# A change to a kernel

A Trainium2 kernel in Tile for eight cores. Each change is traced through the code before it is run; then its result is given, and at the end why.

## The inputs

From the reference program:

~~~python
D_MODEL = 2048
BATCH = 1
SEQ = 256
DEPTH = 1
GRID_W = 64
CTX_LEN = 256
NA_HEADS = 8
NA_HEAD_DIM = 128
NA_WIDTH = NA_HEADS * NA_HEAD_DIM
NA_KH_MAX = 8
NA_KW = 16
FT_GROUPS = 4
FT_GROUP_DIM = 128
FT_WIDTH = FT_GROUPS * FT_GROUP_DIM
POOL_WINDOWS = (2, 4, 8, 16)
POOL_GROUP_DIM = 128
POOL_WIDTH = len(POOL_WINDOWS) * POOL_GROUP_DIM
SC_WIDTH = 512
SC_CONV = 3
N_BRANCH = 4
IN_WIDTH = 3 * NA_WIDTH + FT_WIDTH + POOL_WIDTH + 3 * SC_WIDTH
D_FF = 256 * math.ceil(8 * D_MODEL / (3 * 256))
N_MOD = 6
RMS_EPS = 1e-6
kernel_name = 'hybrid_natten_fnet_pool_shortconv_dit'
_drawn_inputs = setup_float32
def setup_float32(seed: int = 0) -> dict:
    key = jax.random.key(0)
    ks = jax.random.split(key, 32)
    f32 = jnp.float32
    L = DEPTH
    D = D_MODEL
    def nrm(k, shape, scale):
        return jax.random.normal(k, shape, f32) * scale
    return {
        'x': nrm(ks[0], (BATCH, SEQ, D), 1.0),
        'c': nrm(ks[1], (BATCH, D), 1.0),
        'ctx': nrm(ks[2], (BATCH, CTX_LEN, D), 1.0),
        'c_ctx': nrm(ks[3], (D,), 1.0),
        'w_mod': nrm(ks[4], (L, D, N_MOD * D), D ** -0.5),
        'b_mod': nrm(ks[5], (L, N_MOD * D), 0.01),
        'norm1_w': 1.0 + nrm(ks[6], (L, D), 0.05),
        'w_in': nrm(ks[7], (L, D, IN_WIDTH), D ** -0.5),
        'q_norm_w': 1.0 + nrm(ks[8], (L, NA_HEAD_DIM), 0.05),
        'k_norm_w': 1.0 + nrm(ks[9], (L, NA_HEAD_DIM), 0.05),
        'rpb': nrm(ks[10], (L, NA_HEADS, 2 * NA_KH_MAX - 1, 2 * NA_KW - 1), 0.5),
        'w_pool': nrm(ks[11], (L, len(POOL_WINDOWS), POOL_GROUP_DIM, POOL_GROUP_DIM), POOL_GROUP_DIM ** -0.5),
        'pool_scale': 1.0 + nrm(ks[12], (L, POOL_WIDTH), 0.05),
        'conv_w': nrm(ks[13], (L, SC_CONV, SC_WIDTH), SC_CONV ** -0.5),
        'w_gate': nrm(ks[14], (L, N_BRANCH, D, D), D ** -0.5),
        'w_pa': nrm(ks[15], (L, NA_WIDTH, D), NA_WIDTH ** -0.5),
        'w_pb': nrm(ks[16], (L, FT_WIDTH, D), FT_WIDTH ** -0.5),
        'w_pc': nrm(ks[17], (L, POOL_WIDTH, D), POOL_WIDTH ** -0.5),
        'w_pd': nrm(ks[18], (L, SC_WIDTH, D), SC_WIDTH ** -0.5),
        'w_o': nrm(ks[19], (L, D, D), D ** -0.5),
        'norm2_w': 1.0 + nrm(ks[20], (L, D), 0.05),
        'w_ffn_gate': nrm(ks[21], (L, D, D_FF), D ** -0.5),
        'w_ffn_up': nrm(ks[22], (L, D, D_FF), D ** -0.5),
        'w_ffn_down': nrm(ks[23], (L, D_FF, D), D_FF ** -0.5),
    }
def setup_float32(seed=0):
    import zlib
    import numpy as np
    out = dict(_drawn_inputs(seed))
    spreads = {}
    factors = {'ctx': 2.671,
     'b_mod': 2.836,
     'q_norm_w': 8.0,
     'k_norm_w': 8.0,
     'rpb': 5.824,
     'pool_scale': 4.224,
     'norm2_w': 2.701}
    for name, (base, spread) in spreads.items():
        noise = np.random.default_rng([zlib.crc32(name.encode()), seed]).standard_normal(out[name].shape)
        drawn = base * np.exp(spread * noise) if base else spread * noise
        out[name] = jnp.asarray(drawn.astype(out[name].dtype))
    for name, factor in factors.items():
        out[name] = (out[name] * factor).astype(out[name].dtype)
    return out
def setup_inputs():
    return {k: jnp.asarray(v).astype(jnp.bfloat16) for k, v in setup_float32(0).items()}
~~~

## The kernel

This version passes the check below.

~~~python
import math
from contextlib import ExitStack
import ml_dtypes
import numpy as np
import concourse.bass as bass
from concourse import mybir
BF = mybir.dt.bfloat16
F32 = mybir.dt.float32
ALU = mybir.AluOpType
ACT = mybir.ActivationFunctionType
AXL = mybir.AxisListType
ALL = ("core_a", "core_b", "hbm")
G8 = [list(range(8))]
EPS = 1e-6
NEG = -30000.0
LEAD = 2.4
def input_shard_spec():
    return {
        "ctx": (None, ALL, None),
        "rpb": (None, ALL, None, None),
        "conv_w": (None, None, ALL),
        "w_gate": (None, None, None, ALL),
        "w_pa": (None, None, ALL),
        "w_pb": (None, None, ALL),
        "w_pc": (None, None, ALL),
        "w_pd": (None, None, ALL),
        "w_o": (None, None, ALL),
        "norm2_w": (None, ALL),
        "w_ffn_gate": (None, None, ALL),
        "w_ffn_up": (None, None, ALL),
        "w_ffn_down": (None, None, ALL),
    }
def _tables():
    L, C = 256, 128
    l = np.arange(L)
    c = np.arange(C)
    ang_l = 2 * np.pi * ((l[:, None] * l[None, :]) % L) / L
    ang_c = 2 * np.pi * ((c[:, None] * c[None, :]) % C) / C
    a1 = np.zeros((8, L, L))
    a2 = np.zeros((8, L, L))
    b1 = np.zeros((8, C, C))
    b2 = np.zeros((8, C, C))
    flags = np.zeros((8, 128, 2), np.float32)
    for r in range(4):
        a1[r] = np.cos(ang_l) / 16.0
        a2[r] = np.sin(ang_l) / 16.0
        b1[r] = np.cos(ang_c) / math.sqrt(C)
        b2[r] = -np.sin(ang_c) / math.sqrt(C)
        flags[r, :, 1] = 1.0
    for g, w in enumerate((2, 4, 8, 16)):
        m = np.zeros((L, L))
        for p in range(L):
            lo, hi = max(p - w // 2, 0), min(p - w // 2 + w, L)
            m[p, lo:hi] = 1.0 / (hi - lo)
            m[p, p] -= 1.0
        a1[4 + g] = m.T
        flags[4 + g, :, 0] = 1.0
    j = np.arange(64)
    cs = np.clip(j - 8, 0, 48)
    mask = np.where((j[None, :] >= cs[:, None]) & (j[None, :] < cs[:, None] + 16), 0.0, NEG)
    mask = np.concatenate([mask, mask], 0)
    bf = ml_dtypes.bfloat16
    ta = np.stack([a1, a2], 1).reshape(8, 2, 2, 128, L).transpose(0, 3, 1, 2, 4).reshape(8, 128, 1024)
    tb = np.stack([b1, b2], 1).transpose(0, 2, 1, 3).reshape(8, 128, 256)
    packed = np.concatenate([ta, tb, np.broadcast_to(mask, (8, 128, 64)), flags], 2)
    return dict(t_all=packed.astype(bf), t_id=np.eye(128).astype(bf))
def kernel(tc, ins, outs):
    nc = tc.nc
    v, s, g, te, sy = nc.vector, nc.scalar, nc.gpsimd, nc.tensor, nc.sync
    out = outs[0]
    tab = {k: nc.inline_tensor(a, name=k) for k, a in _tables().items()}
    scratch = nc.dram_tensor("rpb_scratch", [7, 64, 128], BF)
    def kp(ap, p=128):
        return ap.rearrange("(k p) c -> p k c", p=p)
    es = ExitStack()
    P = es.enter_context(tc.sbuf_pool(name="persist", bufs=1))
    PS = es.enter_context(tc.psum_pool(name="ps", bufs=1))
    def acc(name, shape, dt=F32):
        return PS.tile(shape, dt, name=name, tag="acc", bufs=4)
    def wk(name, shape, dt=F32):
        return PS.tile(shape, dt, name=name, tag="wk", bufs=4)
    U = P.tile([128, 10256], BF, name="U")
    V = P.tile([128, 4096], BF, name="V")
    m1g = P.tile([128, 8, 8], F32, name="m1g")
    W = P.tile([128, 4096], BF, name="W")
    brF = W[:, 0:2048].rearrange("p (r f) -> p r f", r=8)
    brH = W[:, 2048:4096].rearrange("p (r f) -> p r f", r=8)
    xg2 = [U[:, 4096:6160].rearrange("p (r f) -> p r f", r=8), U[:, 6160:8208].rearrange("p (r f) -> p r f", r=8)]
    brC = P.tile([64, 8, 256], BF, name="brC")
    brC2 = P.tile([128, 4, 256], BF, name="brC2")
    yg = [U[:, i * 2048:(i + 1) * 2048].rearrange("p (r f) -> p r f", r=8) for i in range(2)]
    ssg = P.tile([8, 256], F32, name="ssg")
    actm, actm2 = brC, brC2
    xg = U[:, 0:4096].rearrange("p (r f) -> p r f", r=8)
    cg = U[:, 4096:8192].rearrange("p (r f) -> p r f", r=8)
    actg = [z[:, i * 2048:(i + 1) * 2048].rearrange("p (r f) -> p r f", r=8) for z in (U, W) for i in range(2)]
    actl = [U[:, 8208 + i * 1024:9232 + i * 1024].rearrange("p (r f) -> p r f", r=8) for i in range(2)]
    hT = V[:].rearrange("p (k t) -> p k t", k=16)
    fin = V[:].rearrange("p (t r f) -> p t r f", t=2, r=8)
    R1 = P.tile([128, 22528], BF, name="R1")
    R2 = P.tile([128, 16384], BF, name="R2")
    R3 = P.tile([128, 16384], BF, name="R3")
    win = R1[:, 0:11264].rearrange("p (k c) -> p k c", k=16)
    hcT = R1[:, 11264:15360].rearrange("p (k t) -> p k t", k=16)
    xr = R1[0:64, 15360:17408]
    xn = R1[0:64, 17408:19456]
    xs = R1[:, 19456:19968].rearrange("p (k t) -> p k t", k=16)
    cs_ = R1[:, 19968:20480].rearrange("p (k t) -> p k t", k=16)
    tabs = R1[:, 20480:21826]
    tA = tabs[:, 0:1024].rearrange("p (w t l) -> p w t l", w=2, t=2)
    tB = tabs[:, 1024:1280].rearrange("p (w c) -> p w c", w=2)
    msk = tabs[:, 1280:1344]
    flgb = tabs[:, 1344:1346]
    wgu = R1[:].rearrange("p (k c) -> p k c", k=16)
    wg = R2[:].rearrange("p (i k c) -> p i k c", i=4, k=16)
    wd = R2[:, 0:10240].rearrange("p (r j c) -> p r j c", r=8, j=5)
    wdm = R2[:, 10240:11264].rearrange("p (q c) -> p q c", q=4)
    wm = [R3[:, o:o + 4096].rearrange("p (k c) -> p k c", k=16) for o in (0, 4096, 8192, 12288, 0, 4096)]
    wp = P.tile([128, 20, 256], BF, name="wp")
    wo = P.tile([128, 16, 256], BF, name="wo")
    ident = P.tile([128, 128], BF, name="ident")
    identf = P.tile([128, 128], F32, name="identf")
    early_cm = tc.sbuf_pool(name="early", bufs=1)
    E = early_cm.__enter__()
    es.enter_context(tc.manual_schedule())
    cc = es.enter_context(tc.collective(
        replica_groups=G8,
        shared_outs=[U[:], V[:], W[:], m1g[:], brC[:], ssg[:]],
        sems=22,
    ))
    nsem = [0]
    def send(dst, src, repeat=None, rearrange=None):
        sem = cc.sems[nsem[0]]
        nsem[0] += 1
        inc = cc.remote_dma_broadcast_einops(dst, src, remote_sem=sem, repeat=repeat, rearrange=rearrange)
        cc.wait_inc(sem, inc, acquire=[dst])
    stream = []
    SYNC = mybir.DependencyInfo(mybir.DependencyClass.Sync, mybir.DependencyReason.DATA)
    def load(eng, dst, src, cost):
        ins_ = eng.dma_start(out=dst, in_=src)
        behind = 0.0
        for prev, c_ in reversed(stream):
            if behind >= LEAD:
                tc.add_manual_dep(ins_.ins, prev.ins.name, SYNC, reason="stream")
                break
            behind += c_
        stream.append((ins_, cost))
    c4 = E.tile([32, 128], BF, name="c4")
    s.dma_start(out=c4[0:16, :], in_=ins["c"][0].rearrange("(k p) -> k p", p=128))
    s.dma_start(out=c4[16:32, :], in_=ins["c_ctx"].rearrange("(k p) -> k p", p=128))
    s.dma_start(out=xr[32:64, :], in_=ins["ctx"][0])
    pid = sy.partition_id()
    sy.dma_start(out=xr[0:32, :], in_=ins["x"][0, bass.ds(pid * 32, 32), :])
    def load_mod(m):
        for k in range(0, 16, 4):
            load(sy, wm[m][:, k:k + 4], kp(ins["w_mod"][0, k * 128:(k + 4) * 128, bass.ds(pid * 256 + m * 2048, 256)]), 0.79)
    load_mod(0)
    load_mod(1)
    rows = E.tile([28, 128], BF, name="rows")
    for i in range(2):
        sy.dma_start(out=rows[i * 6:i * 6 + 6, :],
                     in_=ins["b_mod"][0].rearrange("(m z) -> m z", m=6)[:, bass.ds(pid * 256 + i * 128, 128)])
    mh = P.tile([128, 8], F32, name="mh")
    g.memset(mh[:], -0.5)
    g.dma_start(out=ident[:], in_=tab["t_id"][:, :])
    g.dma_start(out=rows[12:28, :], in_=ins["norm1_w"][0].rearrange("(k p) -> k p", p=128))
    pad = E.tile([7, 128], BF, name="pad")
    g.memset(pad[:], 0.0)
    g.dma_start(out=pad[:, 48:79], in_=ins["rpb"][0, 0, 4:11, :])
    nw = E.tile([4, 128], BF, name="nw")
    cwr = E.tile([3, 64], BF, name="cwr")
    g.dma_start(out=nw[0:1, :], in_=ins["q_norm_w"][:, :])
    g.dma_start(out=nw[1:2, :], in_=ins["k_norm_w"][:, :])
    g.dma_start(out=nw[2:4, :], in_=ins["norm2_w"][0].rearrange("(k p) -> k p", p=128))
    g.dma_start(out=cwr[:], in_=ins["conv_w"][0])
    uT = E.tile([64, 258], BF, name="uT")
    g.memset(uT[:], 0.0)
    ones = P.tile([128, 1], BF, name="ones")
    g.memset(ones[:], 1.0)
    onesf = P.tile([8, 1], F32, name="onesf")
    g.memset(onesf[:], 1.0)
    wpl = E.tile([128, 128], BF, name="wpl")
    psr = E.tile([1, 128], BF, name="psr")
    xo = E.tile([128, 2, 256], BF, name="xo")
    for k in range(16):
        src = ins["w_in"][0, k * 128:(k + 1) * 128]
        load(sy, win[:, k, 0:512].rearrange("p (j c) -> p j c", j=4),
             src[:, 0:4096].rearrange("p (j c) -> p j c", j=4)[:, :, bass.ds(pid * 128, 128)], 0.73)
        load(sy, win[:, k, 512:704].rearrange("p (j c) -> p j c", j=3),
             src[:, 4096:5632].rearrange("p (j c) -> p j c", j=3)[:, :, bass.ds(pid * 64, 64)], 0.27)
    BR = (1, 2, 0, 3)
    for i in BR:
        for k in range(0, 16, 4):
            load(sy, wg[:, i, k:k + 4], kp(ins["w_gate"][0, i, k * 128:(k + 4) * 128]), 0.79)
        if i == 1:
            sy.dma_start(out=tabs, in_=tab["t_all"][bass.ds(pid, 1)].rearrange("o p c -> p (o c)"))
            sy.dma_start(out=wpl[:], in_=ins["w_pool"][0, bass.ds(pid % 4, 1)].rearrange("o p c -> p (o c)"))
            sy.dma_start(out=psr[:], in_=ins["pool_scale"][:, bass.ds((pid % 4) * 128, 128)])
        if i == 3:
            sy.dma_start(out=xo[:], in_=ins["x"][0, :, bass.ds(pid * 256, 256)].rearrange("(t p) c -> p t c", p=128))
    load(sy, wp[:, 8:12], kp(ins["w_pb"][0]), 0.79)
    load(sy, wp[:, 12:16], kp(ins["w_pc"][0]), 0.79)
    for k in range(0, 8, 4):
        load(sy, wp[:, k:k + 4], kp(ins["w_pa"][0, k * 128:(k + 4) * 128]), 0.79)
    load(sy, wp[:, 16:20], kp(ins["w_pd"][0]), 0.79)
    th4 = E.tile([32, 128], F32, name="th4")
    s.activation(th4[:], c4[:], ACT.Tanh, scale=0.5)
    sl4 = E.tile([32, 128], BF, name="sl4")
    v.scalar_tensor_tensor(sl4[:], th4[:], 1.0, c4[:], ALU.add, ALU.mult)
    pc = wk("pc", [128, 32], BF)
    te.transpose(pc[:], sl4[:], ident[0:32, 0:32])
    sT = P.tile([128, 2, 16], BF, name="sT")
    v.tensor_scalar(sT[:].rearrange("p v k -> p (v k)"), pc[:], 0.5, None, ALU.mult)
    ssq = E.tile([64, 2], F32, name="ssq")
    s.activation(xn[:, 0:1024], xr[:, 0:1024], ACT.Square, scale=1.0 / math.sqrt(2048.0), accum_out=ssq[:, 0:1])
    v.tensor_tensor_reduce(xn[:, 1024:2048], xr[:, 1024:2048], xr[:, 1024:2048], 1.0 / 2048.0, 0.0, ALU.mult, ALU.add, ssq[:, 1:2])
    rs = E.tile([64, 1], F32, name="rs")
    v.scalar_tensor_tensor(rs[:], ssq[:, 0:1], EPS, ssq[:, 1:2], ALU.add, ALU.add)
    g.tensor_tensor(rs[:], rs[:], mh[0:64, 0:1], ALU.pow)
    v.tensor_scalar(xn[:, 0:1024], xr[:, 0:1024], rs[:], None, ALU.mult)
    s.activation(xn[:, 1024:2048], xr[:, 1024:2048], ACT.Identity, scale=rs[:])
    for h in range(2):
        pxt = wk(f"pxt{h}", [128, 8, 64], BF)
        for k in range(8):
            te.transpose(pxt[:, k, :], xn[:, (h * 8 + k) * 128:(h * 8 + k + 1) * 128], ident[0:64, 0:64])
        v.tensor_copy(xs[:, h * 8:h * 8 + 8], pxt[:, :, 0:32])
        s.copy(cs_[:, h * 8:h * 8 + 8], pxt[:, :, 32:64])
    send(xg, xs.rearrange("p k t -> p (k t)"), repeat="R p f -> S p R f")
    prow = wk("prow", [128, 28], BF)
    te.transpose(prow[:], rows[:], ident[0:28, 0:28])
    bT = P.tile([128, 2, 6], F32, name="bT")
    v.tensor_copy(bT[:].rearrange("p i m -> p (i m)"), prow[:, 0:12])
    n1T = E.tile([128, 16], F32, name="n1T")
    v.tensor_copy(n1T[:], prow[:, 12:28])
    def mod_mm(ps, m, nv):
        for i in range(2):
            for k in range(16):
                te.matmul(ps[:, i, :], wm[m][:, k, i * 128:(i + 1) * 128], sT[:, 0:nv, k], start=(k == 0), stop=(k == 15))
    pm1 = wk("pm1", [128, 2, 2, 2])
    for m in range(2):
        mod_mm(pm1[:, m], m, 2)
    m1s = E.tile([128, 2, 2, 2], F32, name="m1s")
    v.tensor_tensor(m1s[:], pm1[:], bT[:, :, 0:2].rearrange("p i m -> p m i")[:, :, :, None].broadcast_to([128, 2, 2, 2]), ALU.add)
    send(m1g[:], m1s[:].rearrange("p m i v -> p (m i v)"), repeat="R p f -> S p R f")
    send(cg, cs_.rearrange("p k t -> p (k t)"), repeat="R p f -> S p R f")
    for m in range(2, 5):
        load_mod(m)
    for k in range(0, 16, 4):
        load(sy, wo[:, k:k + 4], kp(ins["w_o"][0, k * 128:(k + 4) * 128]), 0.79)
    bias_t = E.tile([128, 2, 4, 64], BF, name="bias_t")
    g.dma_start(out=scratch[:, :, :], in_=pad[:, None, :].broadcast_to([7, 64, 128]))
    for rr in range(4):
        src = bass.AP(scratch, (3 - rr) * 8192 + 63, [[127, 64], [8192, 4], [1, 64]])
        g.dma_start(out=bias_t[(rr % 2) * 64:(rr % 2) * 64 + 64, rr // 2], in_=src)
    v.tensor_copy(identf[:], ident[:])
    pnw = wk("pnw", [128, 4], BF)
    te.transpose(pnw[:], nw[:], ident[0:4, 0:4])
    pcw = wk("pcw", [64, 4], BF)
    te.transpose(pcw[:, 0:3], cwr[:], ident[0:3, 0:3])
    nwT = P.tile([128, 4], F32, name="nwT")
    v.tensor_copy(nwT[:], pnw[:])
    qks = E.tile([128, 1], F32, name="qks")
    v.scalar_tensor_tensor(qks[:], nwT[:, 0:1], 128.0 ** -0.5, nwT[:, 1:2], ALU.mult, ALU.mult)
    cw = E.tile([64, 3], F32, name="cw")
    v.tensor_copy(cw[:], pcw[:, 0:3])
    m1v = m1g[:].rearrange("p r (m i v) -> p r m i v", m=2, i=2)
    A1 = E.tile([128, 16, 2], F32, name="A1")
    v.scalar_tensor_tensor(A1[:].rearrange("p (r i) v -> p r i v", i=2), m1v[:, :, 1], 1.0,
                           n1T[:].rearrange("p (r i) -> p r i", i=2)[:, :, :, None].broadcast_to([128, 8, 2, 2]), ALU.add, ALU.mult)
    for k in range(16):
        v.tensor_scalar(hT[:, k, :].rearrange("p (r t) -> p r t", r=8), xg[:, :, k * 32:(k + 1) * 32],
                        A1[:, k, 0:1], m1v[:, k // 2, 0, k % 2, 0:1], ALU.mult, ALU.add)
        s.activation(hcT[:, k, :].rearrange("p (r t) -> p r t", r=8), cg[:, :, k * 32:(k + 1) * 32],
                     ACT.Identity, scale=A1[:, k, 1:2], bias=m1v[:, k // 2, 0, k % 2, 1:2])
    psA = [acc(f"psA{t}", [128, 512]) for t in range(2)]
    psB = acc("psB", [128, 2, 192])
    psC = acc("psC", [128, 2, 256])
    for k in range(16):
        st, sp = k == 0, k == 15
        for t in range(2):
            te.matmul(psA[t][:], hT[:, k, t * 128:(t + 1) * 128], win[:, k, 0:512], start=st, stop=sp)
            te.matmul(psB[:, t, :], hT[:, k, t * 128:(t + 1) * 128], win[:, k, 512:704], start=st and t == 0, stop=sp,
                      skip_group_check=True)
        for t in range(2):
            te.matmul(psC[:, t, :], hcT[:, k, t * 128:(t + 1) * 128], win[:, k, 128:384], start=st and t == 0, stop=sp,
                      skip_group_check=True)
    th = {}
    def gate_mm(i, ct):
        pg = wk(f"pg{i}{ct}", [128, 256])
        for k in range(16):
            te.matmul(pg[:], wg[:, i, k, ct * 128:(ct + 1) * 128], hT[:, k, :], start=(k == 0), stop=(k == 15))
        return pg
    def gate_act(i, ct, pg):
        if i not in th:
            th[i] = P.tile([128, 2, 256], BF, name=f"th{i}")
        s.activation(th[i][:, ct], pg[:], ACT.Tanh, scale=0.5)
    ss = E.tile([128, 6], F32, name="ss")
    jk = E.tile([128, 128], F32, name="jk")
    fx = E.tile([128, 2, 128], BF, name="fx")
    sv = E.tile([128, 2, 128], BF, name="sv")
    uu = E.tile([128, 2, 64], BF, name="uu")
    vv = E.tile([128, 4, 128], BF, name="vv")
    for t in range(2):
        s.activation(jk[:], psA[t][:, 0:128], ACT.Square, scale=128.0 ** -0.5, accum_out=ss[:, t:t + 1])
        s.activation(jk[:], psA[t][:, 128:256], ACT.Square, scale=128.0 ** -0.5, accum_out=ss[:, 2 + t:3 + t])
    for t in range(2):
        s.activation(jk[:], psC[:, t, 0:128], ACT.Square, scale=128.0 ** -0.5, accum_out=ss[:, 4 + t:5 + t])
    v.tensor_copy(sv[:], psB[:, :, 0:128])
    v.tensor_tensor(uu[:], psB[:, :, 128:192], sv[:, :, 0:64], ALU.mult)
    for t in range(2):
        v.tensor_copy(fx[:, t], psA[t][:, 384:512])
    rq = E.tile([128, 6], F32, name="rq")
    v.tensor_scalar(rq[:], ss[:], EPS, None, ALU.add)
    g.tensor_tensor(rq[:], rq[:], mh[:, 0:6], ALU.pow)
    for t in range(2):
        s.copy(vv[:, t], psA[t][:, 256:384])
    s.copy(vv[:, 2:4], psC[:, :, 128:256])
    qn = E.tile([128, 2, 128], BF, name="qn")
    kn = E.tile([128, 4, 128], BF, name="kn")
    for t in range(2):
        v.tensor_scalar(qn[:, t], psA[t][:, 0:128], rq[:, t:t + 1], None, ALU.mult)
        v.tensor_scalar(kn[:, t], psA[t][:, 128:256], rq[:, 2 + t:3 + t], None, ALU.mult)
        v.tensor_scalar(kn[:, 2 + t], psC[:, t, 0:128], rq[:, 4 + t:5 + t], None, ALU.mult)
    pu = wk("pu", [64, 2, 256], BF)
    for t in range(2):
        te.transpose(pu[:, 0, t * 128:(t + 1) * 128], uu[:, t], ident[:])
        te.transpose(pu[:, 1, t * 128:(t + 1) * 128], sv[:, t, 64:128], ident[:])
    pps = wk("pps", [128, 2], BF)
    te.transpose(pps[:, 0:1], psr[:], ident[0:1, 0:1])
    flg = E.tile([128, 2], F32, name="flg")
    v.tensor_copy(flg[:], flgb)
    v.scalar_tensor_tensor(tB[:, 0, :], wpl[:], flg[:, 0:1], tB[:, 0, :], ALU.mult, ALU.add)
    fscl = E.tile([128, 1], F32, name="fscl")
    v.scalar_tensor_tensor(fscl[:], pps[:, 0:1], flg[:, 0:1], flg[:, 1:2], ALU.mult, ALU.add)
    v.tensor_tensor(bias_t[:].rearrange("p t a c -> p (t a) c"), bias_t[:].rearrange("p t a c -> p (t a) c"),
                    msk[:, None, :].broadcast_to([128, 8, 64]), ALU.add)
    pg10 = gate_mm(1, 0)
    pw = acc("pw", [128, 2, 256])
    for w in range(2):
        for t in range(2):
            te.matmul(pw[:, w], fx[:, t], tA[:, w, t, :], start=(w == 0 and t == 0), stop=(t == 1), skip_group_check=True)
    pws = E.tile([128, 2, 256], BF, name="pws")
    s.copy(pws[:], pw[:])
    gate_act(1, 0, pg10)
    pq = acc("pq", [128, 256], BF)
    for t in range(2):
        te.transpose(pq[:, t * 128:(t + 1) * 128], qn[:, t], ident[:])
    pk = acc("pk", [128, 512], BF)
    for t in range(4):
        te.transpose(pk[:, t * 128:(t + 1) * 128], kn[:, t], ident[:])
    qT = E.tile([128, 256], BF, name="qT")
    kT = E.tile([128, 512], BF, name="kT")
    v.tensor_scalar(qT[:], pq[:], qks[:], None, ALU.mult)
    v.tensor_copy(kT[:], pk[:])
    y0 = E.tile([64, 256], F32, name="y0")
    yc = E.tile([64, 256], BF, name="yc")
    v.tensor_copy(uT[:, 1:257], pu[:, 0, :])
    v.tensor_scalar(y0[:], uT[:, 1:257], cw[:, 1:2], None, ALU.mult)
    v.scalar_tensor_tensor(y0[:], uT[:, 0:256], cw[:, 0:1], y0[:], ALU.mult, ALU.add)
    v.scalar_tensor_tensor(y0[:], uT[:, 2:258], cw[:, 2:3], y0[:], ALU.mult, ALU.add)
    v.tensor_tensor(yc[:], y0[:], pu[:, 1, :], ALU.mult)
    send(brC[:], yc[:], repeat="R p f -> S p R f")
    pf2 = acc("pf2", [128, 256])
    for w in range(2):
        te.matmul(pf2[:], tB[:, w, :], pws[:, w], start=(w == 0), stop=(w == 1))
    fo = E.tile([128, 256], BF, name="fo")
    s.activation(fo[:], pf2[:], ACT.Identity, scale=fscl[:])
    send(brF, fo[:], repeat="R p f -> S p R f")
    pg11 = gate_mm(1, 1)
    Sp = []
    for t in range(2):
        sp_ = acc(f"S{t}", [128, 512])
        te.matmul(sp_[:], qT[:, t * 128:(t + 1) * 128], kT[:], start=True, stop=False, skip_group_check=True)
        te.matmul(sp_[:, 0:256], ident[:], bias_t[:, t].rearrange("p a c -> p (a c)"), start=False, stop=True,
                  skip_group_check=True)
        Sp.append(sp_)
    gate_act(1, 1, pg11)
    pg20 = gate_mm(2, 0)
    pT = E.tile([128, 4, 256], BF, name="pT")
    nm = E.tile([128, 2], F32, name="nm")
    es_ = E.tile([128, 2], F32, name="es_")
    ri = E.tile([128, 2], F32, name="ri")
    pf = [E.tile([128, 512], F32, name=f"pf{t}") for t in range(2)]
    pb = [E.tile([128, 512], BF, name=f"pb{t}") for t in range(2)]
    for t in range(2):
        v.tensor_reduce(nm[:, t:t + 1], Sp[t][:], AXL.X, ALU.max, negate=True)
    for t in range(2):
        s.activation(pf[t][:], Sp[t][:], ACT.Exp, bias=nm[:, t:t + 1], accum_out=es_[:, t:t + 1])
    for t in range(2):
        v.reciprocal(ri[:, t:t + 1], es_[:, t:t + 1])
        v.tensor_scalar(pb[t][:], pf[t][:], ri[:, t:t + 1], None, ALU.mult)
    gate_act(2, 0, pg20)
    pg21 = gate_mm(2, 1)
    gate_act(2, 1, pg21)
    for t in range(2):
        ppt = acc(f"ppt{t}", [128, 4, 128], BF)
        for j in range(4):
            te.transpose(ppt[:, j, :], pb[t][:, j * 128:(j + 1) * 128], ident[:])
        v.tensor_copy(pT[:, :, t * 128:(t + 1) * 128], ppt[:])
    pxo = wk("pxo", [128, 2, 256], BF)
    for t in range(2):
        for co in range(2):
            te.transpose(pxo[:, co, t * 128:(t + 1) * 128], xo[:, t, co * 128:(co + 1) * 128], ident[:])
    xoT = P.tile([128, 2, 256], BF, name="xoT")
    v.tensor_copy(xoT[:], pxo[:])
    pg00 = gate_mm(0, 0)
    gate_act(0, 0, pg00)
    po = acc("po", [128, 256])
    for j in range(4):
        te.matmul(po[:], vv[:, j], pT[:, j, :], start=(j == 0), stop=(j == 3))
    oT = E.tile([128, 256], BF, name="oT")
    v.tensor_copy(oT[:], po[:])
    send(brH, oT[:], repeat="R p f -> S p R f")
    for h in range(2):
        g.dma_start(out=brC2[h * 64:(h + 1) * 64], in_=brC[:, h::2, :])
    gate_act(0, 1, gate_mm(0, 1))
    for ct in range(2):
        gate_act(3, ct, gate_mm(3, ct))
    def br_chunks(i):
        if i == 0:
            return [(wp[:, r], brH[:, r, :]) for r in range(8)]
        if i == 1:
            return [(wp[:, 8 + r], brF[:, r, :]) for r in range(4)]
        if i == 2:
            return [(wp[:, 12 + r], brF[:, 4 + r, :]) for r in range(4)]
        return [(wp[:, 16 + q], brC2[:, q, :]) for q in range(4)]
    for hf in range(2):
        tk = slice(hf * 128, (hf + 1) * 128)
        a = P.tile([128, 2, 128], F32, name="ya", tag="ya", bufs=2)
        ys = P.tile([128, 2, 128], BF, name="ys", tag="ys", bufs=2)
        for n, i in enumerate(BR):
            pb_ = wk(f"pb_{i}{hf}", [128, 2, 128])
            ch = br_chunks(i)
            for ct in range(2):
                for q, (w_, x_) in enumerate(ch):
                    te.matmul(pb_[:, ct], w_[:, ct * 128:(ct + 1) * 128], x_[:, tk], start=(q == 0 and ct == 0),
                              stop=(q == len(ch) - 1), skip_group_check=True)
            if n == 0:
                v.scalar_tensor_tensor(a[:], th[i][:, :, tk], 1.0, pb_[:], ALU.add, ALU.mult)
            else:
                b_ = P.tile([128, 2, 128], F32, name="yb", tag="yb", bufs=2)
                v.scalar_tensor_tensor(b_[:], th[i][:, :, tk], 1.0, pb_[:], ALU.add, ALU.mult)
                v.tensor_tensor(ys[:] if n == 3 else a[:], a[:], b_[:], ALU.add)
        send(yg[hf], ys[:].rearrange("p c t -> p (c t)"), repeat="R p f -> S p R f")
    pm2 = acc("pm2", [128, 3, 2, 1])
    for m in range(3):
        mod_mm(pm2[:, m], m + 2, 1)
    m2 = P.tile([128, 3, 2], F32, name="m2")
    v.tensor_tensor(m2[:], pm2[:, :, :, 0], bT[:, :, 2:5].rearrange("p i m -> p m i"), ALU.add)
    A2 = P.tile([128, 2], F32, name="A2")
    v.scalar_tensor_tensor(A2[:], m2[:, 2, :], 1.0, nwT[:, 2:4], ALU.add, ALU.mult)
    g1h = P.tile([128, 2], F32, name="g1h")
    v.tensor_scalar(g1h[:], m2[:, 0, :], 0.5, None, ALU.mult)
    early_cm.__exit__(None, None, None)
    late_cm = tc.sbuf_pool(name="late", bufs=1, reuse_waits="tile")
    Lp = late_cm.__enter__()
    wdn = ins["w_ffn_down"][0]
    srcm = wdn.rearrange("(q h z) c -> h z q c", q=4, h=2)
    srcd = wdn.rearrange("(r w) c -> w r c", r=8)
    def load_gu(lo, hi):
        for k0 in range(0, 16, 2):
            gs = ins["w_ffn_gate"][0, k0 * 128:(k0 + 2) * 128]
            us = ins["w_ffn_up"][0, k0 * 128:(k0 + 2) * 128]
            load(sy, wgu[:, k0:k0 + 2, lo:hi], kp(gs[:, lo:hi]), 0.39 * (hi - lo) / 256)
            if hi == 704:
                load(sy, wgu[:, k0:k0 + 2, 704:768], kp(us[:, 640:704]), 0.2)
            up = min(hi, 640)
            load(sy, wgu[:, k0:k0 + 2, 768 + lo:768 + up], kp(us[:, lo:up]), 0.39 * (up - lo) / 256)
    def load_down(j):
        for r in range(0, 8, 4):
            load(sy, wd[:, r:r + 4, j, :], srcd[j * 128:(j + 1) * 128, r:r + 4], 0.79)
    load_gu(384, 704)
    load_gu(0, 384)
    for h in range(2):
        load(sy, wdm[h * 64:(h + 1) * 64], srcm[h, 640:704], 0.4)
    load_down(3)
    load_down(4)
    load_down(0)
    load_mod(5)
    load_down(1)
    load_down(2)
    x1T = Lp.tile([128, 2, 256], F32, name="x1T")
    sq = Lp.tile([128, 2, 256], BF, name="sq")
    x1s = [Lp.tile([128, 2, 129 - hf], BF, name=f"x1s{hf}") for hf in range(2)]
    v.tensor_copy(x1s[0][:, :, 128], m2[:, 1, :])
    for hf in range(2):
        tk = slice(hf * 128, (hf + 1) * 128)
        psO = acc(f"psO{hf}", [128, 2, 128])
        for co in range(2):
            for ct in range(2):
                for r in range(8):
                    te.matmul(psO[:, co], wo[:, 2 * r + ct, co * 128:(co + 1) * 128], yg[hf][:, r, ct * 128:(ct + 1) * 128],
                              start=(co == 0 and ct == 0 and r == 0), stop=(ct == 1 and r == 7), skip_group_check=True)
        for co in range(2):
            v.scalar_tensor_tensor(x1T[:, co, tk], psO[:, co], g1h[:, co:co + 1], xoT[:, co, tk], ALU.mult, ALU.add)
            v.tensor_scalar(x1s[hf][:, co, 0:128], x1T[:, co, tk], A2[:, co:co + 1], None, ALU.mult)
        send(xg2[hf], x1s[hf][:].rearrange("p c t -> p (c t)"), repeat="R p f -> S p R f")
        s.activation(sq[:, :, tk], x1T[:, :, tk], ACT.Square)
    pss = acc("pss", [1, 256])
    for co in range(2):
        te.matmul(pss[:], ones[:, 0:1], sq[:, co], start=(co == 0), stop=(co == 1))
    sss = Lp.tile([1, 256], F32, name="sss")
    v.tensor_copy(sss[:], pss[:])
    send(ssg[:], sss[:], repeat="R p f -> S (R p) f")
    px1 = acc("px1", [128, 2, 256])
    x1k = Lp.tile([128, 2, 256], F32, name="x1k")
    for t in range(2):
        for co in range(2):
            te.transpose(px1[:, t, co * 128:(co + 1) * 128], x1T[:, co, t * 128:(t + 1) * 128], identf[:])
    s.copy(x1k[:], px1[:])
    def mm_gu(tl_, ks, hf):
        w_ = 129 - hf
        for k in ks:
            for ps, lhs in tl_:
                te.matmul(ps[:, hf * 129:hf * 129 + w_], lhs(k), xg2[hf][:, k // 2, (k % 2) * w_:(k % 2 + 1) * w_],
                          start=(k == 0 and hf == 0), stop=(k == 15), skip_group_check=True)
    def gu_tile(name, u, j, alloc=wk):
        return alloc(name, [128, 258]), lambda k: wgu[:, k, u * 768 + j * 128:u * 768 + (j + 1) * 128]
    ALLK = range(16)
    r2 = Lp.tile([128, 258], F32, name="r2")
    g.memset(r2[:], 1.0)
    def tiles(n_):
        return [Lp.tile([128, 258], F32, name=n2, tag=n2, bufs=2) for n2 in ("tg", "tt", "zg", "tu")]
    def evac(pgt, put, up, np_, dst, lo=0, hi=257, tl=None):
        tg, tt, zg, tu = tl or tiles(0)
        c_ = slice(lo, hi)
        v.tensor_tensor(tg[0:np_, c_], pgt[0:np_, c_], r2[0:np_, c_], ALU.mult)
        if lo == 0:
            v.tensor_scalar(tg[0:np_, 257:258], tg[0:np_, 128:129], 0.5, None, ALU.mult)
        s.activation(tt[0:np_, c_], tg[0:np_, c_], ACT.Tanh, scale=0.5, bias=tg[0:np_, 257:258])
        s.activation(zg[0:np_, c_], tg[0:np_, c_], ACT.Identity, bias=tg[0:np_, 128:129])
        v.tensor_tensor(tu[0:np_, c_], put[up:up + np_, c_], r2[up:up + np_, c_], ALU.mult)
        v.scalar_tensor_tensor(tt[0:np_, c_], tt[0:np_, c_], 1.0, zg[0:np_, c_], ALU.add, ALU.mult)
        if hi - lo == 257:
            two = lambda z: z[0:np_].rearrange("p (h c) -> p h c", h=2)[:, :, 0:128]
            dst = dst.rearrange("p (h c) -> p h c", h=2)
        else:
            two = lambda z: z[0:np_, lo:lo + 128]
        v.scalar_tensor_tensor(dst, two(tu), tu[0:np_, 128:129], two(tt), ALU.add, ALU.mult)
    pd = []
    def down_mixed():
        for t in range(2):
            pd.append(acc(f"pd{t}", [128, 256]))
            for q in range(4):
                te.matmul(pd[t][:], actm2[:, q, t * 128:(t + 1) * 128], wdm[:, q, :], start=(q == 0), stop=False)
    def down(j, t, last=False):
        for r in range(8):
            te.matmul(pd[t][:], actl[t][:, r, :] if last else actg[SLOT[j]][:, r, t * 128:(t + 1) * 128], wd[:, r, j, :],
                      start=False, stop=(last and r == 7))
    JS = (3, 4, 0, 1, 2)
    SLOT = {j: n for n, j in enumerate(JS)}
    def act_out(j, pgt, put):
        aj = Lp.tile([128, 256], BF, name=f"aj{j}")
        evac(pgt, put, 0, 128, aj[:])
        send(actg[SLOT[j]], aj[:], repeat="R p f -> S p R f")
    pmx = acc("pmx", [128, 258])
    hi = [(pmx, lambda k: wgu[:, k, 640:768])] + [gu_tile(f"p{u}{j}", u, j) for j in (3, 4) for u in range(2)]
    mm_gu(hi, ALLK, 0)
    pst = acc("pst", [128, 2])
    for t in range(2):
        te.matmul(pst[:, t:t + 1], ssg[:, t * 128:(t + 1) * 128], onesf[:, 0:1], start=True, stop=True)
    r2c = Lp.tile([128, 2], F32, name="r2c")
    v.tensor_scalar(r2c[:], pst[:], 1.0 / 2048.0, EPS, ALU.mult, ALU.add)
    g.tensor_tensor(r2c[:], r2c[:], mh[:, 0:2], ALU.pow)
    mm_gu(hi[0:1], ALLK, 1)
    mm_gu(hi[1:2], ALLK, 1)
    pr2 = acc("pr2", [128, 256])
    for t in range(2):
        te.matmul(pr2[:, t * 128:(t + 1) * 128], r2c[:, t:t + 1].broadcast_to([128, 128]), identf[:], start=True, stop=True)
    s.copy(r2[:].rearrange("p (h c) -> p h c", h=2)[:, :, 0:128], pr2[:].rearrange("p (h c) -> p h c", h=2))
    mm_gu(hi[2:3], ALLK, 1)
    am = Lp.tile([64, 256], BF, name="am")
    evac(pmx, pmx, 64, 64, am[:])
    send(actm[:], am[:], repeat="R p f -> S p R f")
    act_out(3, hi[1][0], hi[2][0])
    for h in range(2):
        g.dma_start(out=actm2[h * 64:(h + 1) * 64], in_=actm[:, h::2, :])
    mm_gu(hi[3:4], ALLK, 1)
    mm_gu(hi[4:5], ALLK, 1)
    act_out(4, hi[3][0], hi[4][0])
    lo = [gu_tile(f"p{u}{j}", u, j) for j in (0, 1) for u in range(2)]
    for h in range(2):
        for q in range(2):
            for t_ in lo[2 * q:2 * q + 2]:
                for hf in range(2):
                    mm_gu([t_], range(8 * h, 8 * h + 8), hf)
    for q, j in enumerate((0, 1)):
        act_out(j, lo[2 * q][0], lo[2 * q + 1][0])
    down_mixed()
    for j in JS[:4]:
        for t in range(2):
            down(j, t)
    jl = JS[4]
    last = [gu_tile(f"pl{u}", u, jl) for u in range(2)]
    tl = tiles(0)
    al = Lp.tile([128, 2, 128], BF, name="al")
    for hf in range(2):
        for t_ in last:
            mm_gu([t_], ALLK, hf)
        evac(last[0][0], last[1][0], 0, 128, al[:, hf], hf * 129, 129 + hf * 128, tl)
        send(actl[hf], al[:, hf], repeat="R p f -> S p R f")
    pm3 = acc("pm3", [128, 2, 1])
    mod_mm(pm3[:], 5, 1)
    g2h = Lp.tile([128, 2], F32, name="g2h")
    v.tensor_tensor(g2h[:], pm3[:, :, 0], bT[:, :, 5], ALU.add)
    v.tensor_scalar(g2h[:], g2h[:], 0.5, None, ALU.mult)
    pg2 = acc("pg2", [128, 256])
    for co in range(2):
        te.matmul(pg2[:, co * 128:(co + 1) * 128], g2h[:, co:co + 1].broadcast_to([128, 128]), identf[:], start=True, stop=True)
    g2b = Lp.tile([128, 256], F32, name="g2b")
    s.copy(g2b[:], pg2[:])
    for t in range(2):
        down(jl, t, last=True)
        o1 = Lp.tile([128, 256], F32, name=f"o1{t}")
        v.tensor_tensor(o1[:], pd[t][:], g2b[:], ALU.mult)
        o2 = Lp.tile([128, 256], BF, name=f"o2{t}")
        v.tensor_tensor(o2[:], o1[:], x1k[:, t], ALU.add)
        send(fin[:, t], o2[:], repeat="R p f -> S p R f")
        sy.dma_start(out=out[0, t * 128:(t + 1) * 128, :], in_=fin[:, t].rearrange("p r f -> p (r f)"))
    late_cm.__exit__(None, None, None)
    es.close()
~~~

## The check

Each version is built for the chip and then run in the instruction-level simulator with its race detector on. The run must end, and the outputs must be finite and agree with the reference within bounds. A version can fail by a data race, a semaphore race, a deadlock, NaN or inf, wrong values, a read of memory that it has not written, or a refusal by the build. The simulator fills memory that was never written with NaN and refuses most reads of bytes that still belong to an earlier tile. Tile gives a tile its slot at its first write; tiles of one tag take their slots in the order in which the code first writes them, while other ready work may be reordered; a deadlock over slots is found when the kernel is built.

## Change 1, to the kernel above

~~~diff
--- before.py
+++ after.py
@@ -69,7 +69,7 @@
     v, s, g, te, sy = nc.vector, nc.scalar, nc.gpsimd, nc.tensor, nc.sync
     out = outs[0]
     tab = {k: nc.inline_tensor(a, name=k) for k, a in _tables().items()}
-    scratch = nc.dram_tensor("rpb_scratch", [7, 64, 128], BF)
+    scratch = nc.dram_tensor("rpb_scratch", [7, 128], BF)
     def kp(ap, p=128):
         return ap.rearrange("(k p) c -> p k c", p=p)
     es = ExitStack()
@@ -248,9 +248,9 @@
     for k in range(0, 16, 4):
         load(sy, wo[:, k:k + 4], kp(ins["w_o"][0, k * 128:(k + 4) * 128]), 0.79)
     bias_t = E.tile([128, 2, 4, 64], BF, name="bias_t")
-    g.dma_start(out=scratch[:, :, :], in_=pad[:, None, :].broadcast_to([7, 64, 128]))
+    g.dma_start(out=scratch[:, :], in_=pad[:])
     for rr in range(4):
-        src = bass.AP(scratch, (3 - rr) * 8192 + 63, [[127, 64], [8192, 4], [1, 64]])
+        src = bass.AP(scratch, (3 - rr) * 128 + 63, [[-1, 64], [128, 4], [1, 64]])
         g.dma_start(out=bias_t[(rr % 2) * 64:(rr % 2) * 64 + 64, rr // 2], in_=src)
     v.tensor_copy(identf[:], ident[:])
     pnw = wk("pnw", [128, 4], BF)
@@ -476,8 +476,8 @@
     load_down(3)
     load_down(4)
     load_down(0)
+    load_down(1)
     load_mod(5)
-    load_down(1)
     load_down(2)
     x1T = Lp.tile([128, 2, 256], F32, name="x1T")
     sq = Lp.tile([128, 2, 256], BF, name="sq")
@@ -586,10 +586,6 @@
                     mm_gu([t_], range(8 * h, 8 * h + 8), hf)
     for q, j in enumerate((0, 1)):
         act_out(j, lo[2 * q][0], lo[2 * q + 1][0])
-    down_mixed()
-    for j in JS[:4]:
-        for t in range(2):
-            down(j, t)
     jl = JS[4]
     last = [gu_tile(f"pl{u}", u, jl) for u in range(2)]
     tl = tiles(0)
@@ -599,6 +595,10 @@
             mm_gu([t_], ALLK, hf)
         evac(last[0][0], last[1][0], 0, 128, al[:, hf], hf * 129, 129 + hf * 128, tl)
         send(actl[hf], al[:, hf], repeat="R p f -> S p R f")
+    down_mixed()
+    for j in JS[:3]:
+        for t in range(2):
+            down(j, t)
     pm3 = acc("pm3", [128, 2, 1])
     mod_mm(pm3[:], 5, 1)
     g2h = Lp.tile([128, 2], F32, name="g2h")
@@ -610,6 +610,7 @@
     g2b = Lp.tile([128, 256], F32, name="g2b")
     s.copy(g2b[:], pg2[:])
     for t in range(2):
+        down(JS[3], t)
         down(jl, t, last=True)
         o1 = Lp.tile([128, 256], F32, name=f"o1{t}")
         v.tensor_tensor(o1[:], pd[t][:], g2b[:], ALU.mult)
~~~

### Trace

1. The hunks, in order.
- `scratch` shrinks from `[7, 64, 128]` to `[7, 128]` in DRAM.
- The write becomes one copy of `pad`. The four reads use offset `(3 - rr) * 128 + 63` and steps `[-1, 64], [128, 4], [1, 64]`.
- `load_down(1)` moves ahead of `load_mod(5)`. This touches `wd[:, :, 1]` (R2), `wm[5]` (R3) and the stream's manual dependencies.
- `down_mixed()` and the first `down` calls move below the `last`/`evac`/`send(actl)` loop. This touches the acc tag, `pd`, `actm2`, `actg` and the wk tag.
- `JS[:4]` becomes `JS[:3]`, and `down(JS[3], t)` goes into the final loop.

2. Does the bias read fetch the same values? The old element (j, a, c) was (3-rr+a)·8192 + 63 + 127j + c. Dividing out 8192 and 128 gives row 3-rr+a, replica j, column 63-j+c. The new address is (3-rr+a)·128 + 63-j+c, the same row and column. At j=0, c=0 the column is 63; at j=32, c=10 it is 41; at j=63, c=63 it is 63. The extremes are 0 and 126, so no address leaves its row.

3. Bounds: rr=0 starts at 447 and reaches 384+63+384+63 = 894 of 896 elements. rr=3 starts at 63 and descends to 0. Every address is inside the tensor, and `g.memset(pad[:], 0.0)` with the DMA into columns 48:79 fills all 7×128 elements before they are copied.

4. Is the operand legal? The negative step is on the DRAM side. The destination still takes its 64 partitions from dim 0 and matches the shape 64×4×64. The last source dim is a contiguous 128-byte run. Reads repeat elements, and the Trainium skill's DMA page allows a source, though not a destination, to repeat. On a negative step in a DMA access pattern the Trainium skill does not say, and no builder check is printed. This remains a residual risk, not a finding.

5. Write before read on `scratch`: both are gpsimd DMAs, and issue order is no completion order. The dependency must come from Tile's access history. Even a plain offset-to-last span, 63 to 447 for rr=3, lies within the written 0..895, so the overlap with the write is seen and the wait is generated.

6. Load order. `wd` covers R2 0:10240 and `wm[5]` is R3 4096:8192, last read as `wm[1]` by `pm1`. The two loads share no bytes. `load` only points `add_manual_dep` at an earlier entry of `stream`, so the swap cannot make a cycle. `load_down(1)` waits for the `wg` readers, as the preceding `load_down(3)`, `(4)`, `(0)` already do. Each consumer follows its load in the code: `down(1)` and `mod_mm(pm3[:], 5, 1)`.

7. PSUM tags. The acc order after the norm is px1, pmx, pst, pr2, pd0, pd1, pm3, pg2, the same before and after; the moved block crosses only wk allocations. `pd0` and `pd1` hold two slots and pm3 and pg2 need the other two; the earlier holders px1, pmx, pst and pr2 end at `x1k`, `evac`, `r2c` and `r2`. In wk, `pl0` and `pl1` need two slots of lo's four, freed by `act_out(0)` and `act_out(1)`. None of those evacuations needs a `down`, so no slot cycle appears.

8. Accumulation. `down_mixed` starts each `pd[t]` at q=0 in its own bank. Then j=3, 4, 0 add 8 matmuls each for both t. pm3 and pg2 start groups in other banks, so their `first_mm` clears none of pd's bits. For t=0 the final loop adds j=1, then j=2 with `stop` at r=7; t=1 likewise. Every j enters once: 4 + 5·8 matmuls per t, none lost or doubled.

9. Are gathered buffers overwritten while their reads are delayed? j=3,4,0,1 sit in U 0:2048, U 2048:4096, W 0:2048 and W 2048:4096. The now earlier `actl` sends land in U 8208:10256, disjoint from those and from `xg2` (4096:8208). `actm2` is brC2, with no later writer. `fin` is V. The delayed reads find intact data, and `acquire=[dst]` still covers each buffer.

10. Semaphores and cross-core waits. The sends keep their code order: am, 3, 4, 0, 1, actl0, actl1, fin0, fin1. Sem indices and the total of 22 are unchanged. `last` reads only `wgu` and `xg2`; its send depends on no `down`. TensorE may wait on a peer's `actg`, but that peer sends it before its own `down`, so no ring closes.

11. Between the two `last` halves, `evac` reads columns of a bank that TensorE writes next. That loop's instructions keep their mutual order, and the bank-level dependency orders them. `down(1, 1)` now follows pd0's evacuation in code but writes a different bank, `pd[1]`.

12. No fault follows from the printed lines. The riskiest new access is the step of -1 on `scratch`; its values and bounds are closed by `(3 - rr) * 128 + 63` with columns 0..126. The forecast is a pass, with a builder refusal of the negative step as the main doubt.

Verdict before the run: it passes the check (chance of passing: 82 in 100).

### Result

The version was refused by the build.

~~~text
ValueError: I-354: neuron-cc cannot compile the DMA traced at kernel.py:295. Its source access pattern on rpb_scratch is [[-1, 64], [128, 4], [1, 64]] ([step, count] in elements, after Bass reshaped it to match the other side), starting at element 447. Dim 0 has a step of -1, and only a later dim may step backwards through DRAM. Issue one DMA for each step of dim 0, or copy in forward order and reorder afterwards (a matmul with a flipped identity reverses the partitions of finite values).
~~~

## Trying a fix

The message rejects the rr=0 bias read: its source on `rpb_scratch` is `[[-1, 64], [128, 4], [1, 64]]`, starting at element 3·128+63 = 447. Dim 0 pairs with the 64 destination partitions and steps -1 through DRAM, where only a later dim may step backwards. The changed `src` line causes this; all four rr values share the step. Step 4 left it as a risk. The addresses themselves are right. A repair that keeps `[7, 128]` can read forward, so partition p gets column p+c, the row of query j=63-p. The reversal then belongs in the matmul that already adds `bias_t` to the scores: a flipped identity within each half of 64. The mask is added to `bias_t` beforehand, so its rows must be reversed too. No other printed DMA steps backwards.

~~~diff
--- before.py
+++ after.py
@@ -59,10 +59,11 @@
     cs = np.clip(j - 8, 0, 48)
     mask = np.where((j[None, :] >= cs[:, None]) & (j[None, :] < cs[:, None] + 16), 0.0, NEG)
-    mask = np.concatenate([mask, mask], 0)
+    mask = np.concatenate([mask[::-1], mask[::-1]], 0)
     bf = ml_dtypes.bfloat16
     ta = np.stack([a1, a2], 1).reshape(8, 2, 2, 128, L).transpose(0, 3, 1, 2, 4).reshape(8, 128, 1024)
     tb = np.stack([b1, b2], 1).transpose(0, 2, 1, 3).reshape(8, 128, 256)
     packed = np.concatenate([ta, tb, np.broadcast_to(mask, (8, 128, 64)), flags], 2)
-    return dict(t_all=packed.astype(bf), t_id=np.eye(128).astype(bf))
+    return dict(t_all=packed.astype(bf), t_id=np.eye(128).astype(bf),
+                t_fl=np.kron(np.eye(2), np.eye(64)[::-1]).astype(bf))
 def kernel(tc, ins, outs):
     nc = tc.nc
@@ -248,8 +249,10 @@
     for k in range(0, 16, 4):
         load(sy, wo[:, k:k + 4], kp(ins["w_o"][0, k * 128:(k + 4) * 128]), 0.79)
+    flip = E.tile([128, 128], BF, name="flip")
+    g.dma_start(out=flip[:], in_=tab["t_fl"][:, :])
     bias_t = E.tile([128, 2, 4, 64], BF, name="bias_t")
     g.dma_start(out=scratch[:, :], in_=pad[:])
     for rr in range(4):
-        src = bass.AP(scratch, (3 - rr) * 128 + 63, [[-1, 64], [128, 4], [1, 64]])
+        src = bass.AP(scratch, (3 - rr) * 128, [[1, 64], [128, 4], [1, 64]])
         g.dma_start(out=bias_t[(rr % 2) * 64:(rr % 2) * 64 + 64, rr // 2], in_=src)
     v.tensor_copy(identf[:], ident[:])
@@ -372,5 +375,5 @@
         sp_ = acc(f"S{t}", [128, 512])
         te.matmul(sp_[:], qT[:, t * 128:(t + 1) * 128], kT[:], start=True, stop=False, skip_group_check=True)
-        te.matmul(sp_[:, 0:256], ident[:], bias_t[:, t].rearrange("p a c -> p (a c)"), start=False, stop=True,
+        te.matmul(sp_[:, 0:256], flip[:], bias_t[:, t].rearrange("p a c -> p (a c)"), start=False, stop=True,
                   skip_group_check=True)
         Sp.append(sp_)
~~~

All steps are now forward, and the largest address is 384+63+384+63 = 894 of 896 elements. The flip returns row 63-p to query p inside each half, and every bias value is finite, so scores match the old ones. `flip` adds 256 bytes per partition to the early pool, which stays smaller than the late pool. The remaining risk is a fault in the moved `down` calls that the refusal hid; the trace found none. Chance of passing: 88 in 100.

The patched version passed the check.

The run confirms that the forward read, the reversed mask and `flip` build and agree with the reference; it was not made on a chip. The patch cures the fault for the check and keeps both the small `scratch` and the moved `down` calls. It gives up the plain identity for the bias, at the price of one more tile and one more load. No hunk was tested alone, and no other place shows this step.

## Why change 1 failed

The deciding rule comes from the message: in a source pattern on DRAM only a later dim may step backwards. Values and bounds do not enter into it. Before the change, each row of `pad` was stored 64 times. The step of 127 moved one replica on and one column back, 128j - j, so dim 0 ran forward while the column still fell with j.

On a chip. The build refuses this version, so no program exists and nothing reaches a chip.

The trace in hindsight. Step 4 put the right question and then kept it as "a residual risk, not a finding". The legality of a backward dim 0 was left unsettled while the forecast leaned on values and bounds. Step 12 named a builder refusal of the negative step as the main doubt, yet still forecast a pass; an address range does not show that a step's sign is accepted in that dim. The printed code held a clue: the old `scratch` wrote every row 64 times, at the cost of a larger tensor, and so had a forward step.

The address arithmetic of steps 2 and 3 recounts correctly. The patched version passes with the moved `down` calls and load order in it.

To carry over. When a DMA's DRAM pattern is rewritten, check the sign of the dim 0 step separately from values and bounds: the build refuses a backward dim 0, and by the message only a later dim may step backwards. A replicated buffer read with a step one short of its row can be a sign that its author kept dim 0 forward on purpose.
